# A change to a kernel

A Trainium2 kernel in raw Bass. Each change is traced through the code before it is run; then its result is given, and at the end why.

## The inputs

From the reference program:

~~~python
D_MODEL = 1024
BATCH = 1
SEQ = 256
DEPTH = 2
N_MIXERS = 4
NORM_EPS = 1e-6
Q_BLOCK = 128
ROPE_THETA = 10000.0
FFN_HIDDEN = -(-(8 * D_MODEL // 3) // 256) * 256
HEAD_DIM = 64
NSA_HEADS = D_MODEL // HEAD_DIM
NSA_GROUPS = 4
NSA_CMP_STRIDE = 16
NSA_CMP_LEN = 2 * NSA_CMP_STRIDE
NSA_CMP_HIDDEN = 4 * HEAD_DIM
NSA_SEL_LEN = 64
NSA_N_SEL = 16
NSA_N_LOCAL = 2
NSA_WINDOW = 512
NSA_IN = NSA_HEADS * HEAD_DIM + 6 * NSA_GROUPS * HEAD_DIM + 3 * NSA_HEADS
MLA_HEADS = D_MODEL // 64
MLA_Q_LORA = 3 * D_MODEL // 8
MLA_KV_LORA = D_MODEL // 4
MLA_NOPE = 64
MLA_ROPE = 32
MLA_V = 64
MLA_IN = MLA_Q_LORA + MLA_KV_LORA + MLA_ROPE
RET_HEADS = D_MODEL // 256
RET_QK = 256
RET_V = 2 * RET_QK
RET_CHUNK = 128
RET_IN = 2 * RET_HEADS * RET_QK + 2 * RET_HEADS * RET_V
SSD_INNER = 2 * D_MODEL
SSD_HEADDIM = 64
SSD_HEADS = SSD_INNER // SSD_HEADDIM
SSD_GROUPS = 4
SSD_STATE = 128
SSD_CONV = 4
SSD_CHUNK = 128
SSD_CONV_CH = SSD_INNER + 2 * SSD_GROUPS * SSD_STATE
~~~

The reference program's inputs, by name, type and shape:

~~~text
x: float32 [1, 256, 1024]
c: float32 [1, 1024]
positions: int32 [1, 256]
ada_w: float32 [2, 1024, 6144]
ada_b: float32 [2, 6144]
norm_mix: float32 [2, 1024]
norm_ffn: float32 [2, 1024]
ffn_w_in: float32 [2, 1024, 5632]
ffn_w_out: float32 [2, 2816, 1024]
nsa_w_in: float32 [1, 1024, 2608]
nsa_q_norm: float32 [1, 64]
nsa_k_norm: float32 [1, 3, 64]
nsa_cmp_pe: float32 [1, 2, 32, 64]
nsa_cmp_w1: float32 [1, 2, 2048, 256]
nsa_cmp_w2: float32 [1, 2, 256, 64]
nsa_w_out: float32 [1, 1024, 1024]
mla_w_in: float32 [1, 1024, 672]
mla_q_a_norm: float32 [1, 384]
mla_kv_a_norm: float32 [1, 256]
mla_w_q_b: float32 [1, 384, 1536]
mla_w_kv_b: float32 [1, 256, 2048]
mla_q_norm: float32 [1, 96]
mla_k_norm: float32 [1, 96]
mla_w_out: float32 [1, 1024, 1024]
ret_w_in: float32 [0, 1024, 6144]
ret_gn_w: float32 [0, 2048]
ret_w_out: float32 [0, 2048, 1024]
ssd_w_in: float32 [0, 1024, 5152]
ssd_conv_w: float32 [0, 4, 3072]
ssd_conv_b: float32 [0, 3072]
ssd_dt_bias: float32 [0, 32]
ssd_a_log: float32 [0, 32]
ssd_d: float32 [0, 32]
ssd_norm: float32 [0, 2048]
ssd_w_out: float32 [0, 2048, 1024]
~~~

## The kernel

This version passes the check below. Parts that the changes do not touch are left out, as marked.

~~~python
from contextlib import ExitStack
import numpy as np
import concourse.bass as bass
from concourse import mybir
F32 = mybir.dt.float32
F32R = mybir.dt.float32r
BF16 = mybir.dt.bfloat16
I32 = mybir.dt.int32
ACT = mybir.ActivationFunctionType
ALU = mybir.AluOpType
X = mybir.AxisListType.X
P = 128
S = 256
T = S // P
D = 1024
KD = D // P
# ... lines 17 to 21 left out
DH = 64
G = 4
R = H // G
STRIDE = 16
CLEN = 32
NCMP = S // STRIDE - 1
# ... lines 28 to 32 left out
QL, KVL, ROT, NOPE = 384, 256, 32, 64
DQ = NOPE + ROT
QU = R * DQ
# ... lines 36 to 40 left out
NSEG = 12
RING = 4
DOWN_AHEAD = 3
ARING = 3
HALF = 1024
# ... lines 46 to 52 stand in the diff
QA0 = KVW0 + 4
GATE0 = QA0 + 4
CMPK0 = GATE0 + 2
QB0 = CMPK0 + 4
CMPV0 = QB0 + 4
# ... lines 58 to 62 left out
KVB1 = INB1 + 4
QB1 = KVB1 + 4
OUT1 = QB1 + 8
# ... lines 66 to 72 stand in the diff
U_DOWN0 = U_UP0 + FU
U_IN1 = U_DOWN0 + 2
U_KVB1 = U_IN1 + 2
U_QB1 = U_KVB1 + 4
U_OUT1 = U_QB1 + 4
U_UP1 = U_OUT1 + 2
# ... lines 79 to 88 stand in the diff
T_QA = _batches(2, "dve")
T_SCK = _batches(1, "act")
T_CK = _batches(1, "dve")
T_QB = _batches(2, "act")
T_SCV = _batches(1, "act")
# ... lines 94 to 101 left out
LATENTS = ((3, 2), (0, 2), (2, 1))
# ... lines 103 to 107 left out
T_O1 = _batches(len(PIECES), "st")
T_HF1 = _batches(len(PIECES), "st")
T_HID1 = _batches(FU, "st")
def count_before(owners, n, who):
    return sum(o == who for o in owners[:n])
# ... lines 113 to 119 stand in the diff
    return count_before(TP_EMPTIED, batch, "st")
VEC_GAIN, VEC_LAT, VEC_PE, VEC_NSA, VEC_QK = 0, 32, 37, 69, 73
N_VECS = 75
def trunk(nc, x_in, c_in, positions, ada_w, ada_b, norm_mix, norm_ffn, ffn_w_in, ffn_w_out,
          nsa_w_in, nsa_q_norm, nsa_k_norm, nsa_cmp_pe, nsa_cmp_w1, nsa_cmp_w2, nsa_w_out,
# ... lines 125 to 127 left out
    with ctx:
        def sb(name, shape, dt, stack=ctx):
            return stack.enter_context(nc.sbuf_tensor(name, shape, dt))
        def sem(name):
            return ctx.enter_context(nc.semaphore(name))
        raw = sb("raw", [P, RING, 2 * HALF], F32)
        w_hi = sb("w_hi", [P, RING, HALF], F32R)
        w_lo = sb("w_lo", [P, RING, HALF], F32R)
        ada_ring = sb("ada_ring", [P, ARING, D], F32)
        ada_rows = sb("ada_rows", [P, 3, AQ], F32)
        ada_bias = sb("ada_bias", [P, 2, AQ], F32)
# ... lines 139 to 145 left out
        scratch = sb("scratch", [P, 2 * D], F32)
        tfull = sb("tfull", [P, 2, 512], F32)
        ident = sb("ident", [P, P], F32)
        ident_b = sb("ident_b", [P, P], BF16)
# ... lines 150 to 156 stand in the diff
        ada_cols = sb("ada_cols", [P, NSEG, KD], F32)
        scale_cols = sb("scale_cols", [P, 4, KD], F32)
# ... lines 159 to 175 left out
        lin = [ctx.enter_context(nc.psum_tensor(f"lin{n}", [P, 512], F32)) for n in range(4)]
        tp = [ctx.enter_context(nc.psum_tensor(f"tp{n}", [P, 512], F32)) for n in range(2)]
        sc = [ctx.enter_context(nc.psum_tensor(f"sc{n}", [P, 512], F32)) for n in range(2)]
        score = [sc[0], sc[1], lin[2], lin[3]]
# ... lines 180 to 186 stand in the diff
            kdup_o = sb("kdup_o", [P, 2, T * G * 2 * DH], F32, nsa)
            q_t = sb("q_t", [P, H // 2, S], F32, nsa)
# ... lines 189 to 221 left out
        sq_keys = [q_flat[:, 1024:1536], q_flat[:, 1536:2048]]
# ... lines 223 to 232 left out
        small_in = sem("small_in")
        x_in_done = sem("x_in_done")
        landed = [sem(f"landed{n}") for n in range(RING)]
        hi_ready = sem("hi_ready")
        lo_ready = sem("lo_ready")
        slot_used = sem("slot_used")
        unit_empty_act = sem("unit_empty_act")
# ... lines 240 to 243 left out
        tp_empty_dve = sem("tp_empty_dve")
        tp_empty = {"act": tp_empty_act, "dve": tp_empty_dve}
# ... lines 246 to 257 stand in the diff
        ada_out = sem("ada_out")
        consts = sem("consts")
        inv_ready = sem("inv_ready")
        part_done = sem("part_done")
        scales_ready = sem("scales_ready")
        squares = sem("squares")
        xn_ready = sem("xn_ready")
        cond_landed = sem("cond_landed")
        cond_turned = sem("cond_turned")
        vec_ones = sem("vec_ones")
        vec_landed = sem("vec_landed")
        vec_turned = sem("vec_turned")
        vec_ready = sem("vec_ready")
        cond_ready = sem("cond_ready")
# ... lines 272 to 297 left out
        dve_step = sem("dve_step")
# ... lines 299 to 303 left out
        def split_sizes(s):
# ... lines 305 to 308 left out
            if QB1 <= s < OUT1:
                return (2 if (s - QB1) % 2 == 0 else 1) * QU
            return HALF
# ... lines 312 to 318 stand in the diff
            return slot[:, first:first + n]
# ... lines 320 to 326 stand in the diff
        def rotate(engine, link, temp, v, heads, factors):
            hw = ROT // 2
# ... lines 329 to 341 left out
        def weight_slot(b):
            s = 2 * b
            slot = raw[:, b % RING, :]
            def cut(k, c):
# ... lines 346 to 351 stand in the diff
            for first, c0 in NSA_UNITS.items():
                if first <= s < first + 4:
                    return columns(nsa_w_in[0], 2 * (s - first), 4, c0, 512), cut(4, 512)
# ... lines 355 to 376 left out
        vectors = [(VEC_GAIN + (2 * layer + j) * KD, KD, 0, P, g[layer].rearrange("(k p) -> k p", p=P))
# ... lines 378 to 385 left out
        smalls = [
# ... lines 387 to 389 left out
        smalls += [(w2[:, b], nsa_cmp_w2[0, b].rearrange("(k p) d -> p k d", p=P)) for b in range(2)]
        smalls += [(pos_i[:], positions[0].rearrange("(t p) -> p t", p=P))]
# ... lines 392 to 406 stand in the diff
            def load_up(layer, first, b, i):
                load(b, i)
                j = b - first
                k0 = 4 * (j % 2)
                slot = raw[:, b % RING, :].rearrange("p (k two c) -> p k two c", k=4, two=2)
                for side in range(2):
# ... lines 413 to 419 stand in the diff
                if b == first:
                    for q in range(2):
                        load_up(layer, first, first + q, None)
                    with sp.Fori(0, (FU - 1) // 2) as i:
# ... lines 424 to 427 left out
                src, dst = weight_slot(b)
                load(b)
                sp.dma_start(dst, src).then_inc(landed[b % RING], 16)
                b += 1
            y = out[0].rearrange("(t p) n -> p t n", p=P)
            for n in range(2):
                for t in range(T):
                    sp.wait_ge(resid, 12 + 2 * n + t + 1)
                    sp.dma_start(y[:, t, 512 * n:512 * n + 512],
                                 x[:, t, 512 * n:512 * n + 512]).then_inc(stored, 16)
            sp.wait_ge(stored, 16 * 2 * T)
        def ada_source(a):
            seg, kt = divmod(a, KD)
# ... lines 441 to 443 left out
        def _(pool):
            steps = [0]
            def link(ins):
                steps[0] += 1
                ins.then_inc(pool_step, 1)
                pool.wait_ge(pool_step, steps[0])
# ... lines 450 to 454 left out
            def issue_bias(seg):
                layer, s6 = divmod(seg, 6)
                if seg in POOL_SEGS:
                    pool.dma_start(acc_of(seg)[0:1, :],
                                   ada_b[layer:layer + 1, s6 * D:(s6 + 1) * D]).then_inc(acc_bias, 16)
                    return
                n = rows_by_pe(seg)
                if n >= 2:
                    pool.wait_ge(ada_biased, n - 1)
                for j in range(4):
# ... lines 465 to 488 stand in the diff
                last = nc.gpsimd.affine_select(
# ... lines 490 to 496 stand in the diff
                if a + ARING < NSEG * KD:
                    if a // KD not in POOL_SEGS:
                        pool.wait_ge(ada_used, chunks_by_pe(a + 1))
                    issue(a + ARING)
            def accumulate(seg):
# ... lines 502 to 506 left out
                pool.wait_ge(acc_bias, 16 * (POOL_SEGS.index(seg) + 1))
# ... lines 508 to 539 left out
        def _(act):
# ... lines 541 to 543 left out
            def link(ins):
                steps[0] += 1
                ins.then_inc(act_step, 1)
                act.wait_ge(act_step, steps[0])
# ... lines 548 to 554 left out
            def high_to(n):
                while made[0] < n:
                    high(made[0])
                    made[0] += 1
            def unit_done(s_end):
                act.wait_ge(slot_used, s_end)
            def squares_of_x(k, n, tiles=range(T)):
                for t in tiles:
                    if k == 0:
                        act.wait_ge(x_in_done, 16)
# ... lines 565 to 569 left out
            def scaled_high(batch, k0, nk, scale, shift=None):
                m = stationary_number(batch)
                parity = scaled_count[0] % 2
                scaled_count[0] += 1
                act.wait_ge(tp_filled, batch + 1)
                if m >= 2:
                    act.wait_ge(st_ready, m - 1)
                for k in range(nk):
                    src = tp[batch % 2][:, k * S:(k + 1) * S]
                    dst = tfull[:, parity, k * S:(k + 1) * S]
                    if shift is None:
                        ins = nc.scalar.activation(dst, src, ACT.Copy, scale=scale[:, k:k + 1])
                    else:
                        ins = nc.scalar.activation(dst, src, ACT.Identity, scale=scale[:, k:k + 1],
                                                   bias=shift[:, k:k + 1])
                link(ins)
# ... lines 586 to 592 stand in the diff
            def high_from_tp(batch, dst):
                act.wait_ge(tp_filled, batch + 1)
                nc.scalar.activation(dst, tp[batch % 2][:], ACT.Copy).then_inc(st_high, 1)
            def output_high(batch0):
                for m, (k0, nk) in enumerate(PIECES):
                    act.wait_ge(tp_filled, batch0 + m + 1)
                    nc.scalar.activation(st_hi[:, k0:k0 + nk, :].rearrange("p k s -> p (k s)"),
                                         tp[(batch0 + m) % 2][:, 0:nk * S], ACT.Copy).then_inc(st_high, 1)
            def attention(n_items, item0, tp0, prob_b, prob_tb):
                for n in range(n_items + 2):
                    if n < n_items:
# ... lines 604 to 608 left out
                        for t in range(T):
                            w = (t + 1) * P
                            c0 = t * P
# ... lines 612 to 621 left out
            def feed_forward(up, down, unit0, tp0):
                def unit(u, i=None):
# ... lines 624 to 637 left out
                    act.wait_ge(slot_used, at(i, up + 4 * u + 4, 8))
# ... lines 639 to 646 left out
                unit(FU - 1)
                made[0] = down + 4
# ... lines 649 to 671 stand in the diff
                    if sq is not None:
                        w = sq.shape[1] // T
                        nc.scalar.activation(sq[:, t * w:(t + 1) * w], bank[:, 0:w], ACT.Square)
                    ev = nc.scalar.activation(dst[:, t, c0:c0 + n], bank[:, 0:n], ACT.Copy)
                ev.then_inc(unit_empty_act, 1)
# ... lines 677 to 680 left out
            def compressed_hidden(b, unit, s_end):
                high_to(s_end + 4)
                unit_done(s_end)
                nc.scalar.activation(tfull[:, 0, b * CH:(b + 1) * CH], lin[2 * (unit % 2)][:, 0:CH],
                                     ACT.Silu).then_inc(unit_empty_act, 1)
            def before_norm(s, k, column_halves=False):
                if not column_halves:
                    high_to(s + 2)
                squares_of_x(k, 0)
                squares_of_x(k, 1, [0])
# ... lines 691 to 698 stand in the diff
                act.wait_ge(tp_empty_act, b + 1)
                for odd in range(2):
                    src = kv_t[64 * odd:64 * odd + 64, b, :].rearrange("p (j s) -> p j s", j=2)
                    act.dma_start(z[0:64, b, odd::2, :], src).then_inc(z_done, 16)
                    act.dma_start(z[64:128, b, odd::2, 0:S - 1], src[:, :, 1:S]).then_inc(z_done, 16)
# ... lines 704 to 760 left out
            def latents(u, s_end, parts):
# ... lines 762 to 764 left out
                c0 = (QL, 0)[u]
# ... lines 766 to 773 left out
            def latent_high(m):
                k0, nk = LATENTS[m]
# ... lines 776 to 830 left out
        def _(dve):
# ... lines 832 to 834 left out
            def link(ins):
                steps[0] += 1
                ins.then_inc(dve_step, 1)
                dve.wait_ge(dve_step, steps[0])
# ... lines 839 to 842 left out
            def low_to(n):
                while made[0] < n:
                    low(made[0])
                    made[0] += 1
# ... lines 847 to 866 left out
            def normalise_x():
                counts["squares"] += 2 * T
                dve.wait_ge(squares, counts["squares"])
                link(nc.vector.tensor_tensor(stat[:, 0, 0:T], stat[:, 0, 0:T], stat[:, 0, T:2 * T], ALU.add))
                reciprocal_roots(T, [(T, D)])
                for n in range(2):
                    for t in range(T):
                        ins = nc.vector.tensor_scalar(
                            scratch[:, t * D + 512 * n:t * D + 512 * n + 512], x[:, t, 512 * n:512 * n + 512],
                            stat[:, 3, t:t + 1], None, ALU.mult)
                    ins.then_inc(xn_ready, 1)
            def scaled_low(k0, nk):
                m = counts["scaled"]
                counts["scaled"] += 1
                counts["st"] += 1
                dve.wait_ge(st_high, counts["st"])
                nc.vector.tensor_tensor(
                    st_lo[:, k0:k0 + nk, :], tfull[:, m % 2, 0:nk * S].rearrange("p (k s) -> p k s", k=nk),
                    st_hi[:, k0:k0 + nk, :].bitcast(F32), ALU.subtract).then_inc(st_ready, 1)
            def modulated(s):
                low_to(s + 2)
                for m, (k0, nk) in enumerate(PIECES):
                    scaled_low(k0, nk)
                    if 1 <= m < 3:
                        low_to(s + 2 + m)
            def low_from_tp(batch, hi, lo, i=None):
                counts["st"] += 1
                dve.wait_ge(st_high, at(i, counts["st"], 2))
# ... lines 895 to 904 stand in the diff
            def ada_columns(seg):
                dve.wait_ge(ada_red, ada_at(seg))
                if seg in POOL_SEGS:
                    nc.vector.tensor_copy(ada_cols[:, seg, :], sc[seg % 2][:, 0:KD]).then_inc(ada_out, 1)
                else:
                    nc.vector.tensor_copy(ada_cols[:, seg, :].rearrange("p (j h) -> p j h", h=2),
                                          sc[seg % 2][:, 256:512].rearrange(
                                              "p (h j r) -> p j h r", h=2, r=32)[:, :, :, 0]).then_inc(ada_out, 1)
            def ada_row(seg, row):
                dve.wait_ge(ada_red, ada_at(seg))
                nc.vector.tensor_copy(gate_rows[:, row, 0:512], sc[0][:])
                nc.vector.tensor_copy(gate_rows[:, row, 512:D], sc[1][:]).then_inc(ada_out, 1)
            def modulation(norm, scale_seg):
                dve.wait_ge(ada_out, ada_at(scale_seg))
                link(nc.vector.tensor_scalar(scale_cols[:, norm, :], ada_cols[:, scale_seg, :], 1.0, None,
                                             ALU.add))
                nc.vector.tensor_tensor(scale_cols[:, norm, :], scale_cols[:, norm, :],
                                        gain_cols[:, norm, :], ALU.mult).then_inc(scales_ready, 1)
# ... lines 923 to 962 left out
            def feed_forward(up, down, unit0, tp0, at_start=lambda: None, at_end=lambda: None):
                st0 = counts["st"]
                def unit(u, i=None):
                    for q in range(4):
                        s = up + 4 * u + 4 + q
                        if q == 2 and (u > 0 or i is not None):
                            batch = tp0 + u - 1
                            dve.wait_ge(st_high, at(i, st0 + u, 2))
                            cols = bass.ds(at(i, (u - 1) * 512, 1024), 512)
                            nc.vector.tensor_tensor(hid_lo[:, cols], tp[batch % 2][:],
                                                    hid_hi[:, cols].bitcast(F32),
                                                    ALU.subtract).then_inc(st_ready, 1)
                        low(s, i)
                    for t in range(T):
                        dve.wait_ge(silu_ready, at(i, silu0 + T * u + t + 1, 2 * T))
                        ins = nc.vector.tensor_tensor(hid[:, u % 2, t, :], silu_a[:, u % 2, t, :],
                                                      lin[2 * ((unit0 + u) % 2) + t][:, HU:2 * HU], ALU.mult)
                    ins.then_inc(unit_empty_dve, 1)
# ... lines 981 to 992 left out
                low_to(down + 5)
                counts["st"] = st0 + FU - 1
                low_from_tp(tp0 + FU - 1, hid_hi[:, (FU - 1) * 512:FU * 512], hid_lo[:, (FU - 1) * 512:FU * 512])
# ... lines 996 to 1011 stand in the diff
            def normed_keys(b, c0):
                link(nc.vector.tensor_reduce(stat[:, 0, 0:T * G], sq_keys[b].rearrange(
                    "p (n d) -> p n d", d=DH), X, ALU.add))
                reciprocal_roots(T * G, [(T * G, DH)])
                src = proj[:, :, c0:c0 + G * DH].rearrange("p t (g d) -> p t g d", g=G)
                dst = kdup_o[:, b, :].rearrange("p (t g u d) -> p t g u d", t=T, g=G, u=2)
# ... lines 1018 to 1022 left out
            def blocks(b):
# ... lines 1024 to 1027 left out
                for g in range(G):
                    zg = z[:, b, g, :].rearrange("p (c m u) -> p u m c", u=2, m=CM // 2)
                    for hm in range(2):
                        src = zg[:, 0, :, hm:hm + NCMP]
# ... lines 1032 to 1040 left out
            def scaled_copy(batch, dst, gain):
                dve.wait_ge(tp_filled, batch + 1)
                nc.vector.tensor_scalar(dst, tp[batch % 2][:], gain, None, ALU.mult).then_inc(tp_empty_dve, 1)
            def normed_queries(half_of):
                c0 = half_of * D // 2
                link(nc.vector.tensor_reduce(stat[:, 0, 0:T * 8], sq_queries[half_of].rearrange(
                    "p (n d) -> p n d", d=DH), X, ALU.add))
                reciprocal_roots(T * 8, [(T * 8, DH)])
                src = proj[:, :, c0:c0 + D // 2].rearrange("p t (h d) -> p t h d", d=DH)
# ... lines 1050 to 1057 stand in the diff
            low_to(12)
            dve.wait_ge(unit_empty_act, 2)
            normed_keys(0, 1536)
            low_to(16)
            blocks(0)
            dve.wait_ge(unit_empty_act, 3)
# ... lines 1064 to 1071 left out
            dve.wait_ge(unit_empty_act, U_QA + 1)
# ... lines 1073 to 1294 left out
            for pair in range(2):
# ... lines 1296 to 1306 left out
                for j in range(2):
                    u = 2 * pair + j
                    src = q_tok[:, :, QU * u:QU * u + QU].rearrange("p t (h d) -> p t h d", h=R)
# ... lines 1310 to 1347 left out
        def _(pe):
            xn = [0]
            def three(bank, a_h, a_l, w_h, w_l, first, last):
                nc.tensor.matmul(bank, a_h, w_h, start=first, stop=False)
                nc.tensor.matmul(bank, a_h, w_l, start=False, stop=False)
                return nc.tensor.matmul(bank, a_l, w_h, start=False, stop=last)
# ... lines 1354 to 1365 left out
            def transposes(batch, pieces, rows=P):
                wait_tp(batch)
                for n, src in enumerate(pieces):
                    ins = nc.tensor.transpose(tp[batch % 2][0:rows, n * P:(n + 1) * P], src, ident[:])
                ins.then_inc(tp_filled, 1)
            def last_unit(unit, s0):
                wait_unit(unit)
                for tiles, slots in ((range(T), (0, 1)), ((0,), (2, 3)), ((1,), (2, 3))):
                    for q in slots:
                        s = s0 + q
                        pe.wait_ge(lo_ready, s + 1)
                        for j, k in enumerate(FOUR[q]):
                            for t in tiles:
                                ah, al = stationary(k)[t]
# ... lines 1380 to 1386 left out
            def unit(unit, s0, slots, n, lhs, wait_st=None, chunk_after=()):
# ... lines 1388 to 1390 left out
                for q, kts in enumerate(slots):
                    s = s0 + q
                    pe.wait_ge(lo_ready, s + 1)
# ... lines 1394 to 1402 left out
                    ins.then_inc(slot_used, 1)
                    if q in chunk_after:
                        ada_chunk()
            def stationary(k):
                return [(st_hi[:, k, t * P:(t + 1) * P], st_lo[:, k, t * P:(t + 1) * P]) for t in range(T)]
            FOUR = [[0, 1], [2, 3], [4, 5], [6, 7]]
            def next_tokens():
# ... lines 1410 to 1416 stand in the diff
                                        for k in range(k0, k0 + nk) for t in range(T)])
            def o_batch(o):
                def batch(batch0, m):
                    k0, nk = PIECES[m]
# ... lines 1421 to 1423 left out
            def st_wait(batch0, batch):
                def wait(k):
                    for m, (k0, nk) in enumerate(PIECES):
                        if k == k0:
                            pe.wait_ge(st_ready, stationary_number(batch0) + m + 1)
                            if m + 2 < len(PIECES):
                                batch(batch0, m + 2)
                return wait
            def rows_product(seg, kt, chunk):
                for j in range(4):
                    ins = nc.tensor.matmul(sc[seg % 2][32 * j:32 * j + 32, 0:AQ], cond_b[:, kt, :],
                                           chunk[:, AQ * j:AQ * j + AQ], start=(kt == 0), stop=(kt == KD - 1))
                return ins
            next_chunk = [EARLY * KD]
            def ada_chunk():
                a = next_chunk[0]
                seg, kt = divmod(a, KD)
                n = a - EARLY * KD
                if kt == 0:
                    pe.wait_ge(ada_biased, rows_by_pe(seg - 1))
                    if seg == 9:
                        pe.wait_ge(ada_out, ada_at(8))
                pe.wait_ge(ada_landed[n % ARING], 16 * (n // ARING + 1))
                rows_product(seg, kt, ada_ring[:, n % ARING, :]).then_inc(ada_used, 1)
                next_chunk[0] += 1
                while next_chunk[0] // KD in POOL_SEGS:
                    next_chunk[0] += KD
            def ada_turned(seg):
                pe.wait_ge(ada_biased, rows_by_pe(seg + 1))
                for h in range(2):
                    ins = nc.tensor.transpose(sc[seg % 2][:, 256 + h * P:256 + (h + 1) * P],
                                              ada_rows[:, seg % 3, h * P:(h + 1) * P], ident[:])
                ins.then_inc(ada_red, 1)
# ... lines 1457 to 1516 left out
            def feed_forward(up, down, unit0, tp0, tp_h, at_start=lambda: None, at_end=lambda: None,
# ... lines 1518 to 1555 left out
                def down_product(k, ns, tiles=range(T)):
                    for t in tiles:
                        c0 = k * S + t * P
# ... lines 1559 to 1565 left out
                for k in range(DOWN_AHEAD):
                    pe.wait_ge(lo_ready, down + k + 1)
                    pe.wait_ge(st_ready, hid0 + k // 2 + 1)
                    down_product(k, [0])
                wait_unit(unit0 + FU + 1)
                for k in range(FK - RING):
                    if k < DOWN_AHEAD:
                        down_product(k, [1]).then_inc(slot_used, 1)
                    else:
                        pe.wait_ge(lo_ready, down + k + 1)
                        pe.wait_ge(st_ready, hid0 + k // 2 + 1)
                        down_product(k, range(2)).then_inc(slot_used, 1)
# ... lines 1578 to 1581 left out
                for k in range(FK - RING, FK):
                    pe.wait_ge(lo_ready, down + k + 1)
                    pe.wait_ge(st_ready, hid0 + k // 2 + 1)
                    ins = down_product(k, [0])
                ins.then_inc(part_done, 1)
                for k in range(FK - RING, FK):
                    ins = down_product(k, [1], [0])
# ... lines 1589 to 1628 stand in the diff
                    transposes(T_K + 2 * b + m, [kdup_o[:, b, t * 512 + g * P:t * 512 + (g + 1) * P]
                                                 for g in (2 * m, 2 * m + 1) for t in range(T)])
            def transposed_queries(part, batch0):
# ... lines 1632 to 1635 left out
            def transposed_hidden(b, batch):
                pe.wait_ge(unit_empty_act, (U_CMPK, U_CMPV)[b] + 1)
                transposes(batch, [tfull[:, 0, (2 * b + j) * P:(2 * b + j + 1) * P] for j in range(2)])
            def compressed(b, batch, hidden_batch):
# ... lines 1640 to 1642 left out
                    ins = nc.tensor.matmul(tp[batch % 2][:, 0:DH], sc_t[:, (2 * b + k) * P:(2 * b + k + 1) * P],
                                           w2[:, b, k, :], start=(k == 0), stop=(k == 1))
# ... lines 1645 to 1650 stand in the diff
                q, j = divmod(k, 4)
                s = GATE0 + q
                if j == 0:
                    pe.wait_ge(lo_ready, s + 1)
# ... lines 1655 to 1659 left out
                if j == 3:
                    ins.then_inc(slot_used, 1)
            compress(0, U_CMPK, CMPK0, None, EACH)
            wait_tp(T_G)
            pe.wait_ge(unit_empty_act, U_GATE + 1)
# ... lines 1665 to 1668 left out
            unit(U_QB, QB0, FOUR, 512, stationary, None, EACH)
            transposed_queries(0, T_QA)
            def keys_of_hidden(k):
                if k == 8:
# ... lines 1673 to 1679 stand in the diff
            next_tokens()
            transposes(T_KC, [scratch[:, 2 * DH:4 * DH]])
# ... lines 1682 to 1698 left out
            def compressed_values(n):
                if n == 2:
# ... lines 1701 to 1703 left out
                    for j in range(8):
                        t, pair, u = j // 4, j // 2 % 2, j % 2
# ... lines 1706 to 1724 left out
            def nsa_v(n, t):
                g, b, h = item_head(n)
                c0 = 1792 + 512 * b + g * DH
# ... lines 1728 to 1746 left out
            def latent_transposes(m):
                k0, nk = LATENTS[m]
# ... lines 1749 to 1819 left out
~~~

## The check

Each version is built for the chip and then run in the instruction-level simulator with its race detector on. The run must end, and the outputs must be finite and agree with the reference within bounds. A version can fail by a data race, a semaphore race, a deadlock, NaN or inf, wrong values, a read of memory that it has not written, or a refusal by the build. The simulator fills memory that was never written with NaN and refuses most reads of bytes that still belong to an earlier tile.

## Change 1, to the kernel above

~~~diff
--- before.py
+++ after.py
@@ -46,7 +46,8 @@
 AQ = D // 4
 EARLY = 2
 POOL_SEGS = (5, 6, 7, 8, 11)
-ADA_ORDER = (0, 1, 3, 4, 2, 5, 6, 7, 8, 9, 10, 11)
+ADA_ORDER = (3, 4, 2, 5, 6, 7, 8, 9, 10, 11)
+BLOCKS = D // AQ
 KVC0 = 0
 KVS0 = KVC0 + 4
 KVW0 = KVS0 + 4
@@ -66,7 +67,7 @@
 UP1 = OUT1 + 8
 DOWN1 = UP1 + 4 * FU
 END = DOWN1 + FK
-NSA_UNITS = {KVC0: 1024, KVS0: 1536, KVW0: 2048, QA0: 0, QB0: 512}
+NSA_UNITS = {KVW0: 2048, QA0: 0, QB0: 512}
 UNIT_EMPTIED = ["act"] * 8 + ["dve"] * (2 + FU + 2) + ["act"] * 10 + ["dve"] * (2 + FU + 2)
 U_KVC, U_KVS, U_KVW, U_QA, U_GATE, U_CMPK, U_QB, U_CMPV = range(8)
 U_OUT0, U_UP0 = 8, 10
@@ -79,10 +80,11 @@
 U_DOWN1 = U_UP1 + FU
 TP_EMPTIED = []
 PIECES = ((0, 1), (1, 1), (2, 2), (4, 2), (6, 2))
+FIRST_PIECES = ((0, 2), (2, 2), (4, 2), (6, 2))
 def _batches(n, *who):
     TP_EMPTIED.extend(who[i % len(who)] for i in range(n))
     return len(TP_EMPTIED) - n
-T_H0 = _batches(len(PIECES), "st")
+T_H0 = _batches(len(FIRST_PIECES), "st")
 T_KVC = _batches(2, "act")
 T_K = _batches(4, "act")
 T_G = _batches(1, "act")
@@ -113,7 +115,7 @@
 def ada_at(seg):
     return ADA_ORDER.index(seg) + 1
 def rows_by_pe(seg):
-    return sum(s not in POOL_SEGS for s in range(seg))
+    return sum(s not in POOL_SEGS for s in range(EARLY, seg))
 def chunks_by_pe(a):
     return sum(n // KD not in POOL_SEGS for n in range(EARLY * KD, a))
 def stationary_number(batch):
@@ -150,7 +152,9 @@
         ones = sb("ones", [P, P], F32)
         tri = sb("tri", [P, P], BF16)
         cmp_mask = sb("cmp_mask", [P, T, H // 2 * CP], BF16)
-        cond_rows = sb("cond_rows", [KD, P], F32)
+        first_rows = sb("first_rows", [4 * KD, P], F32)
+        first_cols = sb("first_cols", [P, 3 * KD], F32)
+        group_heads = sb("group_heads", [P, 1], F32)
         cond_b = sb("cond_b", [P, KD, 32], F32)
         vec_rows = sb("vec_rows", [P, P], F32)
         vec_cols = sb("vec_cols", [P, N_VECS], F32)
@@ -180,7 +184,7 @@
         CMP_BANKS = [lin[2], lin[3], lin[0], lin[1]]
         first_mods = ExitStack()
         with first_mods:
-            ada_first = sb("ada_first", [P, KD, 2 * D], F32, first_mods)
+            ada_first = sb("ada_first", [P, BLOCKS, 2, KD, AQ], F32, first_mods)
         nsa = ExitStack()
         with nsa:
             proj = sb("proj", [P, T, QKV], F32, nsa)
@@ -246,12 +250,16 @@
         st_high = sem("st_high")
         st_ready = sem("st_ready")
         ada_landed = [sem(f"ada_landed{n}") for n in range(ARING)]
-        first_landed = [sem(f"first_landed{n}") for n in range(KD)]
+        first_landed = [sem(f"first_landed{n}") for n in range(2 * BLOCKS)]
+        first_summed = sem("first_summed")
+        first_rowed = sem("first_rowed")
+        first_turned = sem("first_turned")
+        first_scaled = sem("first_scaled")
+        ident_ready = sem("ident_ready")
         bias_zero = sem("bias_zero")
         bias_landed = [sem(f"bias_landed{n}") for n in range(2)]
         acc_bias = sem("acc_bias")
         ada_used = sem("ada_used")
-        ada_summed = sem("ada_summed")
         ada_biased = sem("ada_biased")
         acc_pool = sem("acc_pool")
         ada_red = sem("ada_red")
@@ -312,7 +320,7 @@
         def raw_part(s):
             n = split_sizes(s)
             slot = raw[:, (s // 2) % RING, :]
-            if KVB1 <= s < QB1:
+            if s < KVW0 or KVB1 <= s < QB1:
                 v = slot.rearrange("p (k c) -> p k c", k=2)
                 return v[:, :, (s % 2) * 512:(s % 2 + 1) * 512]
             first = 0 if s % 2 == 0 else (split_sizes(s - 1))
@@ -320,7 +328,7 @@
         def part_of(buf, s):
             n = split_sizes(s)
             v = buf[:, s % RING, 0:n]
-            if KVB1 <= s < QB1:
+            if s < KVW0 or KVB1 <= s < QB1:
                 return v.rearrange("p (k c) -> p k c", k=2)
             return v
         q_factors = [cs_q[:, n] for n in range(4)]
@@ -346,6 +354,8 @@
                 return slot[:, 0:k * c].rearrange("p (k c) -> p k c", k=k)
             def columns(w, k0, k, c0, c):
                 return w.rearrange("(k p) n -> p k n", p=P)[:, k0:k0 + k, c0:c0 + c]
+            if s < KVW0:
+                return columns(nsa_w_in[0], s, 2, 1024, D), cut(2, D)
             for which, first in ((0, CMPK0), (1, CMPV0)):
                 if first <= s < first + 4:
                     return columns(nsa_cmp_w1[0, which], 4 * (s - first), 8, 0, CH), cut(8, CH)
@@ -392,15 +402,18 @@
         N_SMALL = 16 * len(smalls)
         @block.sync
         def _(sp):
-            sp.dma_start(cond_rows[:], c_in[0].rearrange("(k p) -> k p", p=P)).then_inc(cond_landed, 16)
-            for a in range(KD):
-                pair, seg = divmod(a, 2)
-                src = ada_w[0].rearrange("(k p) n -> p k n", p=P)[:, 2 * pair:2 * pair + 2,
-                                                                  seg * D:(seg + 1) * D]
-                sp.dma_start(ada_first[:, a, :].rearrange("p (k n) -> p k n", k=2),
-                             src).then_inc(first_landed[a], 16)
-                if a == 3:
-                    sp.dma_start(x[:], x_in[0].rearrange("(t p) n -> p t n", p=P)).then_inc(x_in_done, 16)
+            firsts = (c_in[0], norm_mix[0], ada_b[0, 0:D], ada_b[0, D:2 * D])
+            for n, src in enumerate(firsts):
+                sp.dma_start(first_rows[n * KD:(n + 1) * KD, :],
+                             src.rearrange("(k p) -> k p", p=P)).then_inc(cond_landed, 16)
+            sp.dma_start(x[:], x_in[0].rearrange("(t p) n -> p t n", p=P)).then_inc(x_in_done, 16)
+            for j in range(BLOCKS):
+                for seg in (1, 0):
+                    c0 = seg * D + AQ * j
+                    sp.dma_start(ada_first[:, j, seg], ada_w[0].rearrange("(k p) n -> p k n", p=P)[
+                        :, :, c0:c0 + AQ]).then_inc(first_landed[2 * j + seg], 16)
+                src, dst = weight_slot(j)
+                sp.dma_start(dst, src).then_inc(landed[j], 16)
             def load(b, i=None):
                 if b >= RING or i is not None:
                     sp.wait_ge(lo_ready, at(i, 2 * (b - RING) + 2, 8))
@@ -413,7 +426,7 @@
                     c0 = at(i, HU * (j // 2), 2 * HU)
                     src = up_view[layer][:, k0:k0 + 4, side, bass.ds(c0, HU)]
                     sp.dma_start(slot[:, :, side, :], src).then_inc(landed[b % RING], 16)
-            b = 0
+            b = BLOCKS
             while b < END // 2:
                 layer = 0 if b < UP1 // 2 else 1
                 first = (UP0, UP1)[layer] // 2
@@ -465,24 +478,21 @@
                     c0 = s6 * D + AQ * j
                     pool.dma_start(ada_bias[32 * j:32 * j + 1, n % 2, :],
                                    ada_b[layer:layer + 1, c0:c0 + AQ]).then_inc(bias_landed[n % 2], 16)
-            ins = nc.gpsimd.memset(ada_bias[:], 0.0)
-            ins.then_inc(bias_zero, 1)
-            pool.wait_ge(bias_zero, 1)
-            for seg in range(EARLY):
-                issue_bias(seg)
+            link(nc.gpsimd.memset(ident[:], 0.0))
+            nc.gpsimd.affine_select(out=ident[:], in_=ident[:], compare_op=ALU.not_equal, fill=1.0, base=0,
+                                    pattern=[[-1, P]], channel_multiplier=1).then_inc(ident_ready, 1)
+            nc.gpsimd.memset(ada_bias[:], 0.0).then_inc(bias_zero, 1)
             for n in range(ROT // 2):
                 f = float(np.float32(np.float64(10000.0) ** (-2.0 * n / ROT)))
                 ins = nc.gpsimd.memset(inv[:, n:n + 1], f)
             ins.then_inc(inv_ready, 1)
             nc.gpsimd.memset(ones[:], 1.0)
-            nc.gpsimd.memset(ident[:], 0.0)
             nc.gpsimd.memset(ident_b[:], 0.0)
             nc.gpsimd.memset(tri[:], 0.0)
             nc.gpsimd.memset(v_cmp[:], 0.0)
             link(nc.gpsimd.memset(cmp_mask[:], 0.0))
-            for t in (ident, ident_b):
-                nc.gpsimd.affine_select(out=t[:], in_=t[:], compare_op=ALU.not_equal, fill=1.0, base=0,
-                                        pattern=[[-1, P]], channel_multiplier=1)
+            nc.gpsimd.affine_select(out=ident_b[:], in_=ident_b[:], compare_op=ALU.not_equal, fill=1.0, base=0,
+                                    pattern=[[-1, P]], channel_multiplier=1)
             nc.gpsimd.affine_select(out=tri[:], in_=tri[:], compare_op=ALU.is_ge, fill=MASKED,
                                     base=0, pattern=[[-1, P]], channel_multiplier=1)
             for t in range(T):
@@ -490,7 +500,14 @@
                     out=cmp_mask[:, t, :], in_=cmp_mask[:, t, :], compare_op=ALU.is_ge, fill=MASKED,
                     base=t * P - CLEN + 1, pattern=[[0, H // 2], [-STRIDE, CP]], channel_multiplier=1)
             last.then_inc(consts, 1)
-            pool.wait_ge(first_landed[KD - 3], 16)
+            pool.wait_ge(vec_ones, 1)
+            for r0, nr, c0, nc_, src in vectors:
+                pool.dma_start(vec_rows[r0:r0 + nr, c0:c0 + nc_], src).then_inc(vec_landed, 16)
+            with nc.allow_non_contiguous_dma(reason="vectors laid out over partitions"):
+                for dst, src in smalls:
+                    pool.dma_start(dst, src).then_inc(small_in, 16)
+            pool.wait_ge(bias_zero, 1)
+            pool.wait_ge(first_landed[2 * BLOCKS - 4], 16)
             for a in range(EARLY * KD, EARLY * KD + ARING):
                 issue(a)
             def issue_next(a):
@@ -586,7 +603,7 @@
                 nc.scalar.activation(st_hi[:, k0:k0 + nk, :], tfull[:, parity, 0:nk * S].rearrange(
                     "p (k s) -> p k s", k=nk), ACT.Copy).then_inc(st_high, 1)
             def modulated(norm, batch0, shift_seg):
-                act.wait_ge(scales_ready, norm + 1)
+                act.wait_ge(scales_ready, norm)
                 for m, (k0, nk) in enumerate(PIECES):
                     scaled_high(batch0 + m, k0, nk, scale_cols[:, norm, k0:k0 + nk],
                                 ada_cols[:, shift_seg, k0:k0 + nk])
@@ -649,23 +666,17 @@
                 high_to(down + 5)
                 high_from_tp(tp0 + FU - 1, hid_hi[:, (FU - 1) * 512:FU * 512])
                 high_to(down + FK)
-            act.wait_ge(vec_ones, 1)
-            for r0, nr, c0, nc_, src in vectors[:4]:
-                act.dma_start(vec_rows[r0:r0 + nr, c0:c0 + nc_], src).then_inc(vec_landed, 16)
             act.wait_ge(cond_turned, 1)
             nc.scalar.activation(cond_b[:], lin[2][:, 0:KD].unsqueeze(2).broadcast_to([P, KD, 32]),
                                  ACT.Silu).then_inc(cond_ready, 1)
-            for r0, nr, c0, nc_, src in vectors[4:]:
-                act.dma_start(vec_rows[r0:r0 + nr, c0:c0 + nc_], src).then_inc(vec_landed, 16)
             squares_of_x(0, 0)
             squares_of_x(0, 1)
-            with nc.allow_non_contiguous_dma(reason="vectors laid out over partitions"):
-                for dst, src in smalls:
-                    act.dma_start(dst, src).then_inc(small_in, 16)
-            high_to(4)
-            modulated(0, T_H0, 0)
-            def empty_unit(unit, s_end, dst, c0, n, sq=None):
-                high_to(s_end + 4)
+            for m, (k0, nk) in enumerate(FIRST_PIECES):
+                high_to(2 * m + 2)
+                act.wait_ge(first_scaled, m + 1)
+                scaled_high(T_H0 + m, k0, nk, scale_cols[:, 0, k0:k0 + nk], ada_cols[:, 0, k0:k0 + nk])
+            def empty_unit(unit, s_end, dst, c0, n, sq=None, ahead=4):
+                high_to(s_end + ahead)
                 unit_done(s_end)
                 for t in range(T):
                     bank = lin[2 * (unit % 2) + t]
@@ -691,8 +702,8 @@
                 high_to(s + 2)
                 squares_of_x(k, 1, [1])
                 high_to(s + 4)
-            empty_unit(U_KVC, KVC0 + 4, proj, 1024, 512)
-            empty_unit(U_KVS, KVS0 + 4, proj, 1536, 512, sq_keys[0])
+            empty_unit(U_KVC, KVW0 - 1, proj, 1024, 512)
+            empty_unit(U_KVS, KVW0, proj, 1536, 512, sq_keys[0], 3)
             for b in range(2):
                 act.wait_ge(tp_filled, T_KVC + b + 1)
                 nc.scalar.activation(kv_t[:, b, :], tp[(T_KVC + b) % 2][:], ACT.Copy).then_inc(tp_empty_act, 1)
@@ -895,10 +906,7 @@
                 nc.vector.tensor_tensor(lo, tp[batch % 2][:], hi.bitcast(F32), ALU.subtract).then_inc(st_ready, 1)
             def ada_biases(seg):
                 n = rows_by_pe(seg)
-                if seg < EARLY:
-                    dve.wait_ge(ada_summed, seg + 1)
-                else:
-                    dve.wait_ge(ada_used, chunks_by_pe((seg + 1) * KD))
+                dve.wait_ge(ada_used, chunks_by_pe((seg + 1) * KD))
                 dve.wait_ge(bias_landed[n % 2], 64 * (n // 2 + 1))
                 nc.vector.tensor_tensor(ada_rows[:, seg % 3, :], sc[seg % 2][:, 0:AQ], ada_bias[:, n % 2, :],
                                         ALU.add).then_inc(ada_biased, 1)
@@ -996,16 +1004,39 @@
             nc.vector.memset(vec_rows[:], 1.0).then_inc(vec_ones, 1)
             nc.vector.memset(kc_t[64:128, 0], 0.0)
             nc.vector.memset(kc_t[0:64, 1], 0.0)
+            dve.wait_ge(cond_turned, 1)
+            link(nc.vector.tensor_copy(first_cols[:], lin[2][:, KD:4 * KD]))
+            shift_bias, scale_bias = first_cols[:, KD:2 * KD], first_cols[:, 2 * KD:3 * KD]
+            nc.vector.tensor_scalar(scale_bias, scale_bias, 1.0, None, ALU.add)
+            dve.wait_ge(ident_ready, 1)
+            link(nc.vector.tensor_reduce(group_heads[:], ident[:].rearrange("p (g r) -> p g r", r=32)[:, :, 0],
+                                         X, ALU.add))
+            def block_rows(j):
+                dve.wait_ge(first_summed, j + 1)
+                if j > 0:
+                    dve.wait_ge(first_turned, j)
+                nc.vector.tensor_copy(ada_rows[:, 0, :], sc[0][:, 0:AQ])
+                nc.vector.tensor_copy(ada_rows[:, 1, :], sc[1][:, 0:AQ]).then_inc(first_rowed, 1)
+            def block_columns(j):
+                dve.wait_ge(first_turned, j + 1)
+                k = slice(2 * j, 2 * j + 2)
+                nc.vector.tensor_tensor(ada_cols[:, 0, k], sc[0][:, AQ:AQ + 2], shift_bias[:, k], ALU.add)
+                link(nc.vector.tensor_tensor(scale_cols[:, 0, k], sc[1][:, AQ:AQ + 2], scale_bias[:, k], ALU.add))
+                nc.vector.tensor_tensor(scale_cols[:, 0, k], scale_cols[:, 0, k], first_cols[:, k],
+                                        ALU.mult).then_inc(first_scaled, 1)
+            normalise_x()
+            block_rows(0)
+            block_columns(0)
+            for m, (k0, nk) in enumerate(FIRST_PIECES):
+                low_to(2 * m + 1)
+                scaled_low(k0, nk)
+                low_to(2 * m + 2)
+                if m + 1 < BLOCKS:
+                    block_rows(m + 1)
+                    block_columns(m + 1)
             dve.wait_ge(vec_turned, 1)
-            nc.vector.tensor_copy(vec_cols[:], lin[3][:, 0:N_VECS]).then_inc(vec_ready, 1)
-            normalise_x()
-            ada_biases(0)
-            ada_biases(1)
-            ada_columns(0)
-            ada_columns(1)
+            nc.vector.tensor_copy(vec_cols[:], sc[0][:, AQ + 2:AQ + 2 + N_VECS]).then_inc(vec_ready, 1)
             dve.wait_ge(vec_ready, 1)
-            modulation(0, 1)
-            modulated(0)
             nc.vector.tensor_scalar(nsa_gains[:, 0:1], nsa_gains[:, 0:1], float(DH ** -0.5), None,
                                     ALU.mult).then_inc(scale_in_gain, 1)
             dve.wait_ge(scale_in_gain, 1)
@@ -1050,8 +1081,7 @@
                 nc.vector.tensor_tensor(src, src, stat[:, 3, 0:T * 8].rearrange(
                     "p (t h) -> p t h", t=T).unsqueeze(3).broadcast_to([P, T, 8, DH]),
                     ALU.mult).then_inc(xn_ready, 1)
-            low_to(8)
-            dve.wait_ge(ada_summed, EARLY)
+            dve.wait_ge(first_summed, BLOCKS)
             nc.vector.memset(k_even[64:128], 0.0)
             nc.vector.memset(k_odd[0:64], 0.0)
             link(nc.vector.memset(scratch[:], 0.0))
@@ -1410,7 +1440,7 @@
                 xn[0] += 1
                 pe.wait_ge(xn_ready, xn[0])
             def x_batch(batch0, m):
-                k0, nk = PIECES[m]
+                k0, nk = (FIRST_PIECES if batch0 == T_H0 else PIECES)[m]
                 if k0 in (0, KD // 2):
                     next_tokens()
                 transposes(batch0 + m, [scratch[:, t * D + k * P:t * D + (k + 1) * P]
@@ -1589,40 +1619,69 @@
                 ins.then_inc(part_done, 1)
                 for k in range(FK - RING, FK):
                     down_product(k, [1], [1]).then_inc(slot_used, 1)
-            pe.wait_ge(consts, 1)
-            pe.wait_ge(cond_landed, 16)
-            nc.tensor.transpose(lin[2][:, 0:KD], cond_rows[:], ident[0:KD, 0:KD]).then_inc(cond_turned, 1)
-            pe.wait_ge(vec_landed, 16 * len(vectors))
-            nc.tensor.transpose(lin[3][:, 0:P], vec_rows[:], ident[:]).then_inc(vec_turned, 1)
+            pe.wait_ge(ident_ready, 1)
+            pe.wait_ge(cond_landed, 16 * 4)
+            nc.tensor.transpose(lin[2][:, 0:4 * KD], first_rows[:], ident[0:4 * KD, 0:4 * KD]).then_inc(cond_turned, 1)
             pe.wait_ge(cond_ready, 1)
-            def first_mods_product(a):
-                pair, seg = divmod(a, 2)
-                pe.wait_ge(first_landed[a], 16)
-                for part in range(2):
-                    ins = rows_product(seg, 2 * pair + part, ada_first[:, a, part * D:(part + 1) * D])
-                if pair == KD // 2 - 1:
-                    ins.then_inc(ada_summed, 1)
-            for a in range(6):
-                first_mods_product(a)
+            def block_product(j):
+                if j > 0:
+                    pe.wait_ge(first_scaled, j)
+                for seg in (1, 0):
+                    pe.wait_ge(first_landed[2 * j + seg], 16)
+                    for kt in range(KD):
+                        g = 32 * (kt % 4)
+                        ins = nc.tensor.matmul(sc[seg][g:g + 32, 0:AQ], cond_b[:, kt, :],
+                                               ada_first[:, j, seg, kt, :], start=(kt < 4), stop=(kt >= 4))
+                ins.then_inc(first_summed, 1)
+            def block_turned(j):
+                pe.wait_ge(first_rowed, j + 1)
+                for seg in (1, 0):
+                    for h in range(2):
+                        ins = nc.tensor.matmul(sc[seg][:, AQ + h:AQ + h + 1], ada_rows[:, seg, h * P:(h + 1) * P],
+                                               group_heads[:], start=True, stop=True)
+                ins.then_inc(first_turned, 1)
+            def first_slot(q, unit, kts):
+                s = 2 * q + unit
+                pe.wait_ge(lo_ready, s + 1)
+                for j in kts:
+                    k = 2 * q + j
+                    for t, (ah, al) in enumerate(stationary(k)):
+                        ins = three(lin[2 * unit + t][:], ah, al, w_hi[:, s % RING, 512 * j:512 * j + 512],
+                                    w_lo[:, s % RING, 512 * j:512 * j + 512], k == 0, k == KD - 1)
+                return ins
+            block_product(0)
             x_batch(T_H0, 0)
             x_batch(T_H0, 1)
-            for a in range(6, KD):
-                first_mods_product(a)
-            ada_turned(0)
-            ada_turned(1)
+            block_turned(0)
+            for q in range(BLOCKS):
+                pe.wait_ge(st_ready, stationary_number(T_H0) + q + 1)
+                if q + 2 < BLOCKS:
+                    x_batch(T_H0, q + 2)
+                first_slot(q, 0, (0, 1)).then_inc(slot_used, 1)
+                if q + 1 < BLOCKS:
+                    block_product(q + 1)
+                    first_slot(q, 1, (0,))
+                    block_turned(q + 1)
+                else:
+                    pe.wait_ge(first_scaled, BLOCKS)
+                    pe.wait_ge(vec_landed, 16 * len(vectors))
+                    nc.tensor.transpose(sc[0][:, AQ + 2:AQ + 2 + P], vec_rows[:], ident[:]).then_inc(vec_turned, 1)
+                    first_slot(q, 1, (0,))
+                first_slot(q, 1, (1,)).then_inc(slot_used, 1)
             KT16 = [[0, 1, 2, 3], [4, 5, 6, 7], [8, 9, 10, 11], [12, 13, 14, 15]]
             def compress(b, u, s0, among=None, chunk_after=()):
                 pe.wait_ge(a_ready, b + 1)
                 unit(u, s0, KT16, CH, lambda k: [(a_hi[:, k, :], a_lo[:, k, :])], among, chunk_after)
             EACH = range(4)
-            unit(U_KVC, KVC0, FOUR, 512, stationary, st_wait(T_H0, x_batch), (2, 3))
-            unit(U_KVS, KVS0, FOUR, 512, stationary, None, EACH)
-            pe.wait_ge(unit_empty_act, 1)
-            for b in range(2):
-                c0 = 1024 + 256 * b
-                transposes(T_KVC + b, [proj[:, t, c0 + P * j:c0 + P * (j + 1)]
-                                       for j in range(2) for t in range(T)])
-            unit(U_KVW, KVW0, FOUR, 512, stationary, None, EACH)
+            def latent_keys(k):
+                if k == 2:
+                    for b in range(2):
+                        c0 = 1024 + 256 * b
+                        transposes(T_KVC + b, [proj[:, t, c0 + P * j:c0 + P * (j + 1)]
+                                               for j in range(2) for t in range(T)])
+            unit(U_KVW, KVW0, FOUR, 512, stationary, latent_keys, EACH)
+            ada_chunk()
+            ada_chunk()
             def transposed_keys(b):
                 next_tokens()
                 for m in range(2):
@@ -1645,6 +1704,8 @@
                 ins.then_inc(tp_filled, 1)
             transposed_keys(0)
             unit(U_QA, QA0, FOUR, 512, stationary, None, EACH)
+            ada_chunk()
+            ada_chunk()
             transposed_keys(1)
             wait_unit(U_GATE)
             for k in range(KD):
@@ -1673,7 +1734,7 @@
                     transposed_hidden(0, T_SCK)
                 elif k == 12:
                     compressed(0, T_CK, T_SCK)
-            compress(1, U_CMPV, CMPV0, keys_of_hidden, (0, 1))
+            compress(1, U_CMPV, CMPV0, keys_of_hidden, EACH)
             transposed_queries(1, T_QB)
             ada_turned(3)
             transposed_hidden(1, T_SCV)
~~~

### Trace

1. Hunks in order.
   - Constants: `ADA_ORDER` loses 0 and 1, `BLOCKS` = 4, `NSA_UNITS` loses KVC and KVS, `FIRST_PIECES` has four pairs, `T_H0` shrinks from 5 batches to 4, `rows_by_pe` counts from segment 2.
   - SBUF: `first_rows`, `first_cols`, `group_heads` replace `cond_rows`; `ada_first` is reshaped.
   - Semaphores: eight `first_landed`, five new ones, `ada_summed` gone.
   - Weight views: `raw_part`, `part_of` and `weight_slot` for s < 8.
   - SP: four small rows, x, eight ada blocks, four weight loads, then `b = BLOCKS`.
   - Pool: `ident` first, vector and small DMAs moved here.
   - ACT: `scales_ready` wait lowered, first norm in four pieces, `empty_unit` gains `ahead`.
   - DVE: `block_rows`, `block_columns`, new first loop.
   - PE: `block_product`, `block_turned`, `first_slot`, `latent_keys`, ada chunks moved.

2. Space. `ada_first` was 8*2048 floats, 64 KiB per partition; now 4*2*8*256 = 16384 floats, the same. The new tiles add about 100 bytes net before padding. The total cannot be formed.

3. Weights. For s = 2q, `columns(nsa_w_in[0], s, 2, 1024, D)` brings k tiles 2q and 2q+1, columns 1024 to 2047. `raw_part` takes 512 columns by s%2, and `part_of` stores k-major. `first_slot` reads `512 * j` for k = 2q+j: KVC for unit 0, KVS for unit 1. Loads 0 to 3 each raise `landed[j]` by 16 and the main loop starts at b = 4 = RING, so the counts continue.

4. First rows. Four DMAs fill partitions 0 to 31, and PE waits `16 * 4`. The transpose puts c, gain, shift bias and scale bias in columns 0, 8, 16 and 24 of `lin[2]`. `first_cols` copies 8:32, so its slices at 8 and 16 match shift and scale. All bytes are written before they are read.

5. Arithmetic of a block. Quadrant `32 * (kt % 4)` gets kt with start and kt+4 without. The Trainium skill's PSUM page says the start flag clears written-bits over the bank within the written quadrants only, so the four groups do not spoil each other. `group_heads` is 1 at partitions 0, 32, 64 and 96. The product with `ada_rows` therefore adds the four partial sums, and column h lands at AQ+h. The second `start=True` clears bits, not the column-AQ data. Block j gives k = 2j, 2j+1, matching `slice(2 * j, 2 * j + 2)`. The matmul operands are SBUF F32 and each DVE add has one PSUM input. Legal and correct.

6. Can the next block overwrite `sc` too early? `block_product(j)` waits `first_scaled >= j`, raised by the last op of `block_columns(j-1)`. `block_rows(j)` waits `first_turned >= j` before rewriting `ada_rows`. Both directions close. The vector transpose into `sc[0][:, 258:386]` waits `first_scaled` 4.

7. Is there a cycle?
   - Trip 0: PE sums block 0, transposes batches 0 and 1, then waits `first_rowed` 1. DVE rows, PE turns, DVE raises `first_scaled` 1. ACT makes batch 0, DVE raises `st_ready` 1.
   - PE q=0 needs `st_ready` 1 and `lo_ready` 1; block 1 needs `first_scaled` 1; unit 1 needs `lo_ready` 2, which DVE makes before `block_rows(1)`.
   - Trip 2: ACT `high_to(6)` needs `slot_used` 2, which PE has after q=0. PE needs `first_rowed` 4, which follows `low_to(6)`.
   - Last: `high_to(8)` needs `slot_used` 4, given after q=1. Batch 3 is transposed at q=1 once batch 1 is free by `st_ready` 2. Then `lo_ready` 7 and 8 follow. No cycle.

8. Memory shared with `ada_first`. ACT first writes `proj` after `slot_used` 7, the increment after `first_slot(3, 0)`, later on PE than `block_product(3)`. The page on TensorE says matmuls complete in program order. DVE's memsets wait `first_summed` 4, also after the last x transposes, so clearing `scratch` is ordered.

9. Units. `lin[0]` and `lin[1]` are complete at increment 7, `lin[2]` and `lin[3]` at 8; `empty_unit` waits exactly these. With `ahead` 3, `high_to` stays at 11 at KVS. `latent_keys` fires at k=2, slot 9, already made. The removed `unit_empty_act` wait is covered by `wait_unit` of the third unit, which reuses bank pair 0. Slot 11 needs `high(11)` after the two `kv_t` copies; the ACT lines that make it are left out.

10. Counts.
    - Chunks: KVW 4+2, QA 4+2, CMPK 4, QB 4, CMPV 4 = 24, segments 2 to 4, before `ada_turned(3)`.
    - `issue_bias(2)` now has n = 0, matching `ada_biases` with n = 0 and bank 0 at 64. `modulated(1, ...)` waits `scales_ready` 1, the first remaining increment.
    - The first chunk writes `sc[0]` behind `lo_ready` 9, which DVE raises after the `vec_cols` read.

11. Does dropping `pe.wait_ge(consts, 1)` leave constants unordered? `ident` has `ident_ready`. `ones`, `v_cmp` and the clears of `ident_b` and `tri` precede the linked memset of `cmp_mask`, whose wait stands before the vector DMAs; `vec_landed` carries that to PE. The three `affine_select` results are behind `consts` alone. Their consumers, and any other wait on `consts`, stand in left-out lines. The point stays open; the semaphore and its increment are kept while the dead `ada_summed` was deleted, which fits another waiter but does not prove one.

12. Two engines on `lin[2]`. ACT reads columns 0:8 and DVE columns 8:32, both released by `cond_turned` 1. No write is concurrent: PE's next write to `lin[2]` is behind `cond_ready` and DVE's later increments. The PSUM page warns that even two reads of one bank and quadrant collide on the chip. As data the reads do not conflict. If the check counts read against read, this is the first fault.

13. Weighing. Values, counts, reuse and progress close on the printed lines. Two risks remain: the paired reads of `lin[2]`, first in time, and the three constants formerly covered by the removed wait. Both would be B. The riskiest new write, the reused `sc` banks, is closed by `pe.wait_ge(first_scaled, j)`. The forecast is a pass, with B as the alternative.

Verdict before the run: it passes the check (chance of passing: 60 in 100).

### Result

The version failed with a data race.

~~~text
PsumBankConflict: PSUM bank conflict (core 0): Activation READ(lin2) and the earlier DVE READ(lin2) both use PSUM bank 2, partitions 0-31, and nothing orders them: the earlier instruction is DVE instruction #4 and engine Activation is only synchronized with DVE instructions through #0.
Prior Instruction I-1910 : DVE TensorCopy wait:S[cond_turned]>=1 out=[dt.float32@first_cols_set:[[24, 128], [1, 24]]] in=[dt.float32@lin2_set+8:[[512, 128], [1, 24]]]  update:S[dve_step]++1
Current Instruction I-789 : ACT Activation wait:S[cond_turned]>=1 out=[dt.float32@cond_b_set:[[256, 128], [1, 256]]] in=[dt.float32@lin2_set:[[512, 128], [1, 8], [0, 32]], 0, 1, 0] func=ActivationFunctionType.Silu  update:S[cond_ready]++1
~~~

## Trying a fix

Step 12 found this fault. DVE instruction #4, the TensorCopy from `lin2_set+8`, and the Silu into `cond_b` both wait only for `cond_turned` 1 and read bank 2, partitions 0-31. The repair must order them; `cond_ready`, raised by the Silu, already exists for that.

~~~diff
--- before.py
+++ after.py
@@ -1005,5 +1005,5 @@
             nc.vector.memset(kc_t[64:128, 0], 0.0)
             nc.vector.memset(kc_t[0:64, 1], 0.0)
-            dve.wait_ge(cond_turned, 1)
+            dve.wait_ge(cond_ready, 1)
             link(nc.vector.tensor_copy(first_cols[:], lin[2][:, KD:4 * KD]))
             shift_bias, scale_bias = first_cols[:, KD:2 * KD], first_cols[:, 2 * KD:3 * KD]
~~~

The Silu waits for `cond_turned` and for nothing from DVE, so the new wait closes no cycle, and its increment places the DVE read after both the transpose and the ACT read. No count changes. PE writes `lin[2]` again only behind later DVE increments. What remains is the risk of step 11: `ident_b`, `tri` and `cmp_mask` without the removed `consts` wait, whose consumers stand in left-out lines. A pass is more likely than not. Chance of passing: 73 in 100.

The patched version failed with a data race.

~~~text
RaceCondition: Single-core race (core 0)
READ(cmp_mask) without proper synchronization with prior op WRITE(cmp_mask) which is Pool instruction #32, but this READ is only synchronized with Pool instructions through #29.
Prior Instruction I-354 :  PL TensorScalarAffineSelect out=[dt.bfloat16@cmp_mask_set:[[512, 128], [1, 256]]] in=[R[Pool_val_-246811958_355], dt.bfloat16@cmp_mask_set:[[512, 128], [1, 256]]] base=-31 pattern=[[0, 8], [-16, 32]] channel_multiplier=1 compare_op=AluOpType.is_ge fill_value=nan 
Current Instruction I-4247 :  PE Matmult wait:S[tp_empty_dve]>=4 out=[dt.float32@lin0_set:[[512, 128], [1, 512]]] in=[dt.bfloat16@cmp_mask_set:[[512, 128], [0, 2], [1, 256]], dt.bfloat16@ident_b_set:[[128, 128], [1, 128]]] start_tensor_calc=True stop_tensor_calc=False tile_size=(128, 128) tile_position=(0, 0) 
~~~

### A second try, on top of the first

The first fault is gone: the check no longer reports `lin2`, and another fault that it hid now shows. PE Matmult I-4247 reads `cmp_mask` and `ident_b`, with PE synchronized with Pool only through #29. The prior write, Pool #32, has `base=-31`, so it is the `affine_select` of `cmp_mask` at t = 0. Counting back gives #31 for `tri`, #30 for `ident_b` and #29 for the linked memset, whose wait precedes the vector DMAs. Thus `vec_landed` carries only #29 to PE. Change 1 set this off by deleting `pe.wait_ge(consts, 1)`, as step 11 left open. The repair must give PE the increment on the last `affine_select`. Placed before the `vec_rows` transpose, the wait also reaches DVE through `vec_turned`, while the early `ident` path stays free of it.

~~~diff
--- before.py
+++ after.py
@@ -1665,4 +1665,5 @@
                 else:
                     pe.wait_ge(first_scaled, BLOCKS)
+                    pe.wait_ge(consts, 1)
                     pe.wait_ge(vec_landed, 16 * len(vectors))
                     nc.tensor.transpose(sc[0][:, AQ + 2:AQ + 2 + P], vec_rows[:], ident[:]).then_inc(vec_turned, 1)
~~~

`consts` is raised by the `affine_select` after #32, so all the masks and `ident_b` are complete before PE goes on to its attention matmuls. Before that increment Pool waits only on its own linked steps, so no cycle arises, and no count or space changes. Readers on ACT come, likely, after later PE increments. The remaining risk is a later fault, such as a shifted chunk or bank order in left-out lines, that this race hid. Chance of passing: 82 in 100.

The patched version passed the check.

The run confirms both waits together: neither reported race remains, though the patched version was not run on a chip. Each wait cures a real missing order. The first wait removes the overlap of DVE's `first_cols` copy with the `Silu`, which was the fault itself; PE's early `ident` path stays. The second wait could also stand at the start of PE, as before the change, at the price of that path. That later ACT readers are covered rests, as the try's "likely" says, on left-out lines; the check reported no race there.

## Why change 1 failed

Two rules decide the case.

The first is bank use. The PSUM page of the Trainium skill sets the unit as the bank within a 32-partition quadrant and counts reads against reads. It measured ScalarE and VectorE reads of one bank and quadrant raising `PSUM_COLLISION`, even at disjoint columns, with wrong data for colliding readers. On trn2, two such reads that overlap in time would therefore risk the error status and wrong data (not run). Before the change only ACT read the transposed `lin[2]`; the vector copy on DVE read `lin[3]`, another bank.

The second is that a DMA's semaphore carries, of its engine's earlier compute, only what a wait or an explicit drain had shown complete to that engine before it issued the DMA. A wait on a linked instruction says nothing of instructions issued after it. Before the change, `pe.wait_ge(consts, 1)` stood ahead of all PE work, so the masks and `ident_b` were complete for every PE read.

The trace in hindsight. Step 12 found the exact pair and the rule, then set it aside with "As data the reads do not conflict" and left open whether the check counts reads. The page cited in that step counts reads against reads. With no wait between the two readers, the step should have ended in a forecast failure, and step 13 should not have forecast a pass over an unclosed fault.

Step 4 is true as far as it goes: it checked who wrote the bytes of `lin[2]`, and which engines read the bank together came up only in step 12.

Step 11's suspicion was a real second fault: with the first one mended, the check failed on `cmp_mask`. The step named the right three constants, and saw that the vector DMAs carry only the work through the linked memset. Its argument that the kept semaphore "fits another waiter" gave that PE read no protection. A removed wait whose increment has no other printed waiter should have counted heavily against a pass. The patched version restores the wait at a later point of PE and passes. The sums in steps 7 and 10 stand on recount.

To carry over. When a change lets two engines access one PSUM bank in the same 32-partition quadrant after the same semaphore, check that the two accesses are ordered, even if both are reads and their columns are disjoint. When it deletes a wait, find for each write that the wait covered another wait that carries that write to its readers.
